# A change to a kernel

A Trainium2 kernel in raw Bass. Each change is traced through the code before it is run; then its result is given, and at the end why.

## The inputs

From the reference program:

~~~python
D_MODEL = 1024
BATCH = 1
SEQ = 256
DEPTH = 1
D_MIX = D_MODEL
ATTN_HEADS = 8
HEAD_DIM = 64
D_ATTN = ATTN_HEADS * HEAD_DIM
CONV_GROUPS = 8
D_CONV = D_MIX - D_ATTN
CONV_WIDTH = 3
IDX_HEADS = 8
IDX_DIM = 64
MAX_TOPK = 256
Q_BLOCK = 128
PEER_HEADS = 8
PEER_KEYS = 128
PEER_EXPERTS = PEER_KEYS * PEER_KEYS
PEER_HALF = 128
PEER_QDIM = 2 * PEER_HALF
PEER_TOPK = 16
EPS = 1e-6
SPLITS = [D_ATTN, D_ATTN, D_ATTN, D_CONV, D_CONV, D_CONV, IDX_HEADS * IDX_DIM, IDX_DIM, IDX_HEADS]
D_IN = sum(SPLITS)
DEPTH_2 = 2
N_Q_HEADS = 8
N_KV_HEADS = 2
ATTN_WIDTH = N_Q_HEADS * HEAD_DIM
KV_WIDTH = N_KV_HEADS * HEAD_DIM
WINDOW = 128
ATTN_BLOCK = 128
GMLP_GROUPS = 4
GMLP_GROUP_DIM = 128
GMLP_WIDTH = GMLP_GROUPS * GMLP_GROUP_DIM
CHUNK = 128
SPLITS_2 = (ATTN_WIDTH, KV_WIDTH, KV_WIDTH, ATTN_WIDTH,
          GMLP_WIDTH, GMLP_WIDTH, GMLP_WIDTH, D_MODEL, D_MODEL)
IN_WIDTH = sum(SPLITS_2)
ALPHA = (2 * DEPTH_2) ** 0.25
BETA = (8 * DEPTH_2) ** -0.25
LN_EPS = 1e-5
def setup_inputs(seed=0):
    out = dict(first_inputs(seed))
    for name, value in second_inputs(seed + 1).items():
        if name != "x":
            out[name + "_2"] = value
    return out
def setup_inputs(seed=0):
    import zlib
    import numpy as np
    out = dict(_drawn_inputs(seed))
    spreads = {}
    factors = {'norm2_w': 3.552,
     'q_norm_w': 8.0,
     'k_norm_w': 8.0,
     'conv_b': 8.0,
     'attn_out_norm_w': 4.049,
     'conv_out_norm_w': 4.512,
     'b_in_2': 8.0,
     'attn_sinks_2': 58.396,
     'gmlp_ln_g_2': 64.0,
     'gmlp_ln_b_2': 64.0,
     'b_spatial_2': 29.177,
     'b_out_2': 3.041}
    for name, (base, spread) in spreads.items():
        noise = np.random.default_rng([zlib.crc32(name.encode()), seed]).standard_normal(out[name].shape)
        drawn = base * np.exp(spread * noise) if base else spread * noise
        out[name] = __import__('jax').numpy.asarray(drawn.astype(out[name].dtype))
    for name, factor in factors.items():
        out[name] = (out[name] * factor).astype(out[name].dtype)
    return out
~~~

## The kernel

This version passes the check below. Parts that the changes do not touch are left out, as marked.

~~~python
from collections import namedtuple
from contextlib import ExitStack
import concourse.bass as bass
from concourse import mybir
ALU = mybir.AluOpType
ACT = mybir.ActivationFunctionType
AX = mybir.AxisListType.X
F32 = mybir.dt.float32
F32R = mybir.dt.float32r
I32 = mybir.dt.int32
U32 = mybir.dt.uint32
P = 128
T = 256
NT = T // P
D = 1024
KC = D // P
HEADS, DH = 8, 64
HC = HEADS * DH // P
TOPK = 64
IDX_SCALE = (64 ** -0.5) * (8 ** -0.5)
ATT_SCALE = DH ** -0.5
EXPERT_HEADS, KEYS, PICKS = 8, 128, 16
LAYERS = 2
ALPHA = (2 * LAYERS) ** 0.25
RMS_EPS, LN_EPS = 1e-6, 1e-5
LOW = -3.0e38
MASKED = -1.0e30
RING = 4
PRING = 4
WUNIT = KC * 256
WPIECE = KC * P
ADA_RING = 5
ADA_TILES = 6 * D // P
ROWS = 8
V_AHEAD = 9
N1W, N2W, B_ADA, CONV_W, CONV_B, ATT_W, CNV_W, Q_W, K_W, COLS = 0, 8, 16, 64, 76, 80, 84, 88, 89, 90
BQ, BK, BUG, BZG, BZA, BGA, BGG, BOUT, LNG, LNB, LCOLS = 0, 4, 5, 9, 13, 17, 25, 33, 41, 49, 57
RV, RVG, RSP, LROWS = 0, 128, 640, 1152
def halves(name, n=512, chunks=KC, width=256):
    return [(name, at, min(width, n - at), chunks) for at in range(0, n, width)]
UNITS_1 = halves("iq") + [("idx", 0, 136, KC)]
for name in ("q", "k", "v", "cc", "cx", "cb"):
    UNITS_1 += halves(name)
UNITS_1 += halves("out", D)
MIX_UNITS = len(UNITS_1)
def queries_of(h):
    return ("wq", h * 2 * KEYS, 2 * KEYS, KC)
def keys_of(h):
    return ("sub", h * 2 * KEYS, 4 * KEYS, 1)
PARKED = (2, 3, 4)
UNITS_1 += [queries_of(0), queries_of(1), keys_of(0), keys_of(2), queries_of(5), queries_of(6), keys_of(4), keys_of(6), queries_of(7)]
UNITS_2 = halves("q") + [("k", 0, P, KC), ("v", 0, P, KC)] + halves("vg") + halves("ug") + halves("zg") + halves("za") + \
    halves("ga", D) + halves("gg", D) + halves("ba", D, HC) + halves("bg", D, HC) + halves("out", D)
# ... lines 54 to 56 left out
def pieces(units):
    out, place = [], 0
    for n, (name, at, width, chunks) in enumerate(units):
        for j in range(width // P):
            out.append(Piece(n, j * P, chunks, place))
            place += 1
        place += name == "idx"
    return out, -(-place // PRING) * PRING
ADA_AFTER = {3: range(16, 21), 6: (21, 22), 7: (23, 24), 8: (25, 26), 9: (27, 28), 18: range(29, 34), 22: range(40, 48)}
ADA_AFTER_PARKED = range(34, 40)
# ... lines 67 to 70 left out
LO_2 = "p" + "d" * 37 + "p" * 20 + "d" * 4
assert len(LO_1) == len(PIECES_1) and len(LO_2) == len(PIECES_2)
def starts(units):
    at = [0]
    for _, _, width, chunks in units:
        at.append(at[-1] + width * chunks)
    return at
AT_1, AT_2 = starts(ALL_UNITS_1), starts(UNITS_2)
EARLY_HEADS = (5, 6, 8)
ROUTE_STEPS = 24
LAYER_STEPS = 32
assert N2 % RING == 0
def head1(h):
    return 2 * (h % 4) + h // 4
class Chain:
    def __init__(self, eng, sem, spare=None):
        self.eng, self.sem, self.base, self.n, self.spare = eng, sem, 0, 0, spare
    def mark(self, ins):
        self.n += 1
        ins.then_inc(self.sem, 1)
    def wait(self, back=0):
        self.eng.wait_ge(self.sem, self.base + self.n - back)
        if self.spare is not None:
            self.eng.sem_inc(self.spare)
    def link(self, ins):
        self.mark(ins)
        self.wait()
    def enter(self, i, per):
        self.start = self.base + self.n
        self.base, self.n, self.per = i * per + self.start, 0, per
    def leave(self, trips):
        assert self.n == self.per, (self.n, self.per)
        self.base, self.n, self.spare = self.start + trips * self.per, 0, None
def build(nc, a, out):
    ctx = ExitStack()
    with ctx:
        def sb(name, shape, dt=F32):
            return ctx.enter_context(nc.sbuf_tensor(name, shape, dt))
        def sem(name):
            return ctx.enter_context(nc.semaphore(name))
# ... lines 111 to 115 left out
        rows = sb("rows", [P, 2 * ROWS, D])
        xT = sb("xT", [P, KC, T])
        hT = sb("hT", [P, KC, T])
        work = sb("work", [P, 8192])
# ... lines 120 to 127 left out
        ident = sb("ident", [P, P])
# ... lines 129 to 143 left out
            def __init__(self, ap, at=0):
                self.ap, self.at = ap, at
            def take(self, n):
                self.at += n
                assert self.at <= self.ap.shape[1]
                return self.ap[:, self.at - n:self.at]
# ... lines 150 to 176 left out
        diag = w3.take(PICKS * P).rearrange("p (j q) -> p j q", q=P)
# ... lines 178 to 187 left out
        picked = w3.take(2 * PICKS).rearrange("p (s k) -> p s k", s=2)
        expert = [w3.take(PICKS).bitcast(I32) for _ in range(2)]
        negtop = w3.take(1)
        gate = w3.take(PICKS)
        gate_sum = w3.take(1)
        gate_inv = w3.take(1)
        dots = w3.take(PICKS)
        act_dots = w3.take(PICKS)
        weight = w3.take(PICKS)
# ... lines 197 to 223 left out
        def full(ap):
            return ap.bitcast(F32)
        pj = ctx.enter_context(nc.psum_tensor("pj", [P, 2, 512], F32))
        aux = ctx.enter_context(nc.psum_tensor("aux", [P, 6, 512], F32))
        h2_tok = [pj[:, :, :].rearrange("p b n -> p (b n)"), aux[:, 0:2, :].rearrange("p b n -> p (b n)")]
# ... lines 229 to 254 left out
        def at(l, per, k):
            return k if l is None else l * per + k
# ... lines 257 to 264 left out
        s_taken, routed, gate_exp, dots_act, diag_ready = (
            sem("s_taken"), sem("routed"), sem("gate_exp"), sem("dots_act"), sem("diag_ready"))
        u_loaded = [sem(f"u_loaded{s}") for s in range(ROWS)]
        v_loaded = [sem(f"v_loaded{s}") for s in range(ROWS)]
        u_used, v_used = sem("u_used"), sem("v_used")
# ... lines 270 to 283 left out
        def seats(banks):
            out, m = [], 0
            for b, n in enumerate(banks):
                out += [(b, j, m, m + n) for j in range(n)]
                m += n
            return out
        SEATS_1, SEATS_2 = seats(BANKS_1), seats(BANKS_2)
        assert len(SEATS_1) == M1 and len(SEATS_2) == M2
        def chunk_out(m, l=None, width=T):
            b, j, _, _ = (SEATS_1 if l is None else SEATS_2)[m]
            return pj[:, b % 2, j * T:j * T + width]
        def chunk_wait(eng, m, l=None):
            if l is None:
                eng.wait_ge(proj, SEATS_1[m][3])
            else:
                eng.wait_ge(proj, l * M2 + (M1 + SEATS_2[m][3]))
        def done(units, token_major):
            n, out = 0, []
            for name, at, width, _ in units:
                for j in range(width // P):
                    if name not in token_major:
                        n += 1
                        out.append(n)
                    else:
                        n += NT if at and j == 0 else 0
                        out.append(n if at else n + 1)
                n += name == "idx"
            return out
# ... lines 312 to 316 left out
        def bank_free(pe, m, l=None):
            own, at_ = (OWN_1, SEATS_1) if l is None else (OWN_2, SEATS_2)
            b, j, first, _ = at_[m]
            if j == 0 and b >= 2:
                last = at_[first - 1][2]
                who = own[last - 1]
                n = own[:last].count(who)
                taken_ = {"a": taken_act, "d": taken_dve}[who]
                if l is None:
                    pe.wait_ge(taken_, n)
                else:
                    pe.wait_ge(taken_, l * {"a": A2, "d": D2}[who] + {"a": A1, "d": D1}[who] + n)
        def w_wait(eng, n, l=None):
            if l is None:
                eng.wait_ge(w_loaded[n % RING], 16 * (n // RING + 1))
            else:
                eng.wait_ge(w_loaded[(N1 + n) % RING], l * (16 * N2 // RING) + 16 * ((N1 + n) // RING + 1))
        def w_slot(n, l=None):
            _, _, width, chunks = (UNITS_1 if l is None else UNITS_2)[n]
            s = n % RING if l is None else (N1 + n) % RING
            return wring[:, s, 0:chunks * width].rearrange("p (k n) -> p k n", n=width)
        def parts(n, l=None):
            piece = (PIECES_1 if l is None else PIECES_2)[n]
            return [z[:, piece.place % PRING, 0:piece.chunks * P].rearrange("p (k n) -> p k n", n=P) for z in (whi, wlo)]
        def part_pairs(n):
            def at_(k, l):
                s = (PIECES_1 if l is None else PIECES_2)[n].place % PRING
                return [z[:, s:s + 2, k * P:(k + 1) * P] for z in (whi, wlo)]
            return at_
        def piece_of_unit(n, l=None):
            piece = (PIECES_1 if l is None else PIECES_2)[n]
            return w_slot(piece.unit, l)[:, :, piece.column:piece.column + P]
        def split_hi(eng, n, l=None):
# ... lines 350 to 358 left out
            elif l is not None:
                last = [k for k, z in enumerate(plan) if z.place <= plan[n].place - PRING + span][-1]
                eng.wait_ge(proj, l * M2 + (M1 + DONE_2[last] - M2))
            if l is None or HI_2[n] == "a":
                nc.scalar.copy(parts(n, l)[0], piece_of_unit(n, l)).then_inc(w_hi["a"], 1)
# ... lines 364 to 366 left out
        def split_lo(eng, who, n, l=None):
            assert (LO_1 if l is None else LO_2)[n] == who
            if l is None:
                eng.wait_ge(w_hi["a"], n + 1)
            else:
                by = HI_2[n]
                eng.wait_ge(w_hi[by], l * HI_2.count(by) + ((len(LO_1) if by == "a" else 0) + HI_2[:n + 1].count(by)))
            hi, lo = parts(n, l)
            eng.tensor_tensor(lo, piece_of_unit(n, l), full(hi), ALU.subtract).then_inc(w_lo[who], 1)
        def split_wait(eng, n, l=None):
            if l is None:
                eng.wait_ge(w_lo[LO_1[n]], LO_1[:n + 1].count(LO_1[n]))
            else:
                who = LO_2[n]
                eng.wait_ge(w_lo[who], l * LO_2.count(who) + (LO_1.count(who) + LO_2[:n + 1].count(who)))
        def last_piece(u, plan):
            return max(n for n, z in enumerate(plan) if z.unit == u)
        def q1(h, t):
            return qn[64 * (h // 4):64 * (h // 4) + 64, h % 4, t * P:(t + 1) * P]
        def k1(h, s):
            return kn[64 * (h // 4):64 * (h // 4) + 64, h % 4, 0:s]
        def q2(h, t):
            return qT[64 * (h // 4):64 * (h // 4) + 64, h % 4, t * P:(t + 1) * P]
        def k2(h, s):
            return kT[64 * (h // 4):64 * (h // 4) + 64, 0:s]
        def probs(buf, t, h):
            s = (t + 1) * P
            return buf[t][:, h * s:(h + 1) * s]
        def probs_T(buf, t, s):
            return buf[t][:, s * HEADS * P:(s + 1) * HEADS * P].rearrange("p (h q) -> p h q", q=P)
        def logit_bank(t, h):
            return aux[:, h // 4, (h % 4) * P:(h % 4 + 1) * P] if t == 0 else \
                aux[:, 2 + h // 2, (h % 2) * T:(h % 2 + 1) * T]
        block = ctx.enter_context(nc.Block())
        @block.sync
        def _(sp):
            sp.dma_start(xT[:, :, :], a["xT"].rearrange("c p t -> p c t")).then_inc(x_loaded, 16)
            def load_ada(n):
                if n >= ADA_RING:
                    sp.wait_ge(ada_used, n - ADA_RING + 1)
                sp.dma_start(ada[:, n % ADA_RING, :], a["w_ada"][n]).then_inc(ada_loaded[n % ADA_RING], 16)
            for n in range(2 * KC):
                load_ada(n)
            for n, (name, at, width, chunks) in enumerate(UNITS_1):
                if n >= RING:
# ... lines 412 to 418 left out
                    else:
                        sp.wait_ge(expert_scores, UNITS_1[was][1] // (2 * KEYS) + 2)
                sp.dma_start(wring[:, n % RING, 0:width * chunks], a["w1"][:, AT_1[n]:AT_1[n + 1]]).then_inc(w_loaded[n % RING], 16)
                for k in ADA_AFTER.get(n, ()):
                    load_ada(k)
                if n == MIX_UNITS - 1:
# ... lines 425 to 427 left out
                    for k in ADA_AFTER_PARKED:
                        load_ada(k)
            sp.wait_ge(queries, 2 * EXPERT_HEADS)
            sp.wait_ge(expert_scores, EXPERT_HEADS)
            sp.wait_ge(v_loaded[ROWS - 1], 16 * NT * EXPERT_HEADS * PICKS // ROWS)
            with sp.Fori(0, LAYERS) as l:
                for n, (name, at, width, chunks) in enumerate(UNITS_2):
                    slot = (N1 + n) % RING
                    if n >= RING:
                        last = last_piece(n - RING, PIECES_2)
                        if last and PIECES_2[last - 1].unit == n - RING and LO_2[last - 1] != LO_2[last]:
                            split_wait(sp, last - 1, l)
                            sp.sem_inc(sp_spare)
                        split_wait(sp, last, l)
                    else:
                        k = last_piece(n - RING + N2, PIECES_2)
# ... lines 444 to 451 left out
        def _(pool):
# ... lines 453 to 456 left out
            pool.memset(ones[:, :], 1.0).then_inc(const_ready, 1)
            pool.memset(zeros[:, 0:1], 0.0).then_inc(u_used, ROWS)
            pool.memset(zeros[:, 1:], 0.0).then_inc(v_used, ROWS)
            pool.memset(mean[:, :], 1.0 / D).then_inc(const_ready, 1)
            chain.link(pool.memset(ident[:, :], 0.0))
            pool.affine_select(out=ident[:, :], in_=ident[:, :], compare_op=ALU.not_equal, fill=1.0, base=0,
                               pattern=[[-1, P]], channel_multiplier=1).then_inc(const_ready, 1)
            chain.link(pool.memset(blk[:, :], 1.0))
            pool.affine_select(out=blk[:, 0:DH], in_=blk[:, 0:DH], compare_op=ALU.is_ge, fill=0.0, base=DH - 1,
                               pattern=[[0, DH]], channel_multiplier=-1).then_inc(const_ready, 1)
# ... lines 467 to 479 left out
            pool.wait_ge(par_loaded, 48)
            pool.affine_select(out=wsT[:, :, :], in_=wsT[:, :, :], compare_op=ALU.is_ge, fill=0.0, base=0,
                               pattern=[[0, LAYERS * 4], [1, P]], channel_multiplier=-1).then_inc(const_ready, 1)
            base = 4 + 2 + 4 + 4 + NT
            for c in range(HC):
                pool.wait_ge(taken_act, base + 4 + c + 1)
                pool.tensor_tensor(u[:, c, 2:], u[:, c, 2:], cc[:, c, :], ALU.mult).then_inc(u_ready, 1)
            def gather(which, par, i, j):
                table, at, loaded, used = (a["peer_u"], 0, u_loaded, u_used) if which == "u" else (a["peer_v"], ROWS, v_loaded, v_used)
                if which == "v" and j < 2 * len(PARKED):
                    pool.wait_ge(queries, 2 * PARKED[j // 2] + 2)
                pool.wait_ge(used, i * (2 * PICKS) + (par * PICKS + j + 1))
                pool.sem_inc(spare)
                pool.indirect_dma_start(
                    out=rows[:, at + j % ROWS, :], out_offset=None, in_=table,
                    in_offset=bass.IndirectOffsetOnAxis(ap=expert[par % 2][:, j:j + 1], axis=0)) \
                    .then_inc(loaded[j % ROWS], 16)
            def picked_rows(par, i, more=True):
                for j in range(V_AHEAD):
                    gather("v", par, i, j)
                if more:
                    pool.wait_ge(routed, 2 * i + (par + 2))
                    pool.sem_inc(spare)
                for k in range(PICKS):
                    if V_AHEAD + k < PICKS:
                        gather("v", par, i, V_AHEAD + k)
                    if more:
                        gather("u", par + 1, i, k)
            pool.wait_ge(routed, 1)
            for j in range(PICKS):
                gather("u", 0, 0, j)
            pairs = NT * EXPERT_HEADS // 2
            with pool.Fori(0, pairs - 1) as i:
                for par in range(2):
                    picked_rows(par, i)
            picked_rows(0, pairs - 1)
            picked_rows(1, pairs - 1, more=False)
            pool.wait_ge(s_taken, NT * EXPERT_HEADS)
            pool.iota(distance, pattern=[[-1, T]], base=P, channel_multiplier=1).then_inc(bias_iota, 1)
            pool.wait_ge(bias_lin, HEADS)
            chain.link(pool.affine_select(out=bias8[:, :, :], in_=bias8[:, :, :], compare_op=ALU.is_ge, fill=MASKED,
                                          base=P, pattern=[[0, HEADS], [-1, T]], channel_multiplier=1))
            pool.affine_select(out=bias8[:, :, :], in_=bias8[:, :, :], compare_op=ALU.is_ge, fill=MASKED,
                               base=-1, pattern=[[0, HEADS], [1, T]], channel_multiplier=-1).then_inc(bias_ready, 1)
            with pool.Fori(0, LAYERS) as l:
                split_hi(pool, 0, l)
                split_lo(pool, "p", 0, l)
# ... lines 527 to 538 left out
        def _(act):
# ... lines 540 to 551 left out
            def round_to(n, l=None):
                for k in range(rounded[0], n):
                    if l is None or HI_2[k] == "a":
                        split_hi(act, k, l)
                rounded[0] = n
# ... lines 557 to 567 left out
            def take(dst, func=ACT.Copy, l=None, width=T, sq_to=None, **kw):
                m = taken[0]
                taken[0] += 1
                chunk_wait(act, m, l)
                if sq_to is not None:
                    nc.scalar.activation(sq_to, chunk_out(m, l, width), ACT.Square).then_inc(qk_sq, 1)
                nc.scalar.activation(dst, chunk_out(m, l, width), func, **kw).then_inc(taken_act, 1)
# ... lines 575 to 593 left out
            def qk_root(n):
                for b in range(2):
                    act.wait_ge(qk_sum, 2 * n + b + 1)
                    nc.scalar.activation(sq[:, 4 * n + 2 * b:4 * n + 2 * b + 2, :].rearrange("p c t -> p (c t)"),
                                         aux[:, 2 * n + b, :], ACT.Sqrt, bias=eps[:, 0:1], scale=1.0 / DH).then_inc(qk_std, 1)
# ... lines 599 to 607 left out
            def exps(s, buf, t, l=None):
                act.wait_ge(s["negmax"], at(l, NT, t + 1))
                for h in range(HEADS):
                    nc.scalar.activation(probs(buf, t, h), probs(buf, t, h), ACT.Exp, bias=smax[:, t, h:h + 1],
                                         accum_out=ssum[:, t, h:h + 1]).then_inc(s["probs"], 1)
            def p_out(s, buf, t, l=None):
                for k in range(t + 1):
                    for hh in range(2):
                        b = 2 * t + 2 * k + hh
                        act.wait_ge(s["p_turned"], at(l, 6, b + 1))
                        nc.scalar.copy(probs_T(buf, t, k)[:, 4 * hh:4 * hh + 4, :].rearrange("p h q -> p (h q)"), aux[:, b, :]) \
                            .then_inc(s["p_out"], 1)
# ... lines 620 to 655 left out
                    round_to(c + 34)
            act.wait_ge(sums, 2)
            nc.scalar.activation(rstd[:, :], aux[:, 5, 0:T], ACT.Sqrt, bias=eps[:, 0:1], scale=1.0 / D).then_inc(std_ready, 1)
            for c in range(KC):
                act.wait_ge(h_scaled, KC + c + 1)
                nc.scalar.activation(hT[:, c, :], hT[:, c, :], ACT.Identity, bias=mod[:, 3 * KC + c:3 * KC + c + 1]).then_inc(h_ready, 1)
            def next_head(g):
                nc.scalar.copy(s_cur[:, :, :].rearrange("p s k -> p (s k)"),
                               s_all[:, bass.ds(g, 1), :].rearrange("p o k -> p (o k)")).then_inc(s_taken, 1)
            def scored(lo, hi):
                for h in range(lo, hi):
                    for s in range(2):
                        act.wait_ge(queries, 2 * h + s + 1)
                        if h >= 2:
                            act.wait_ge(expert_scores, h - 1)
                        nc.scalar.copy(pq[:, h % 2, s, :], aux[:, 4 + s, 0:T]).then_inc(queries_out, 1)
                    act.wait_ge(expert_scores, h + 1)
                    nc.scalar.copy(s_all[:, h::EXPERT_HEADS, :], aux[:, h % 2, :].rearrange("p (n k) -> p n k", n=NT)).then_inc(scores_out, 1)
            def gates(t, par, i, last=False):
                g = t * EXPERT_HEADS + par
                act.wait_ge(routed, 2 * i + (g + 1))
                nc.scalar.activation(gate, top, ACT.Exp, bias=negtop, accum_out=gate_sum).then_inc(gate_exp, 1)
                if not last:
                    next_head(2 * i + (g + 1))
                act.wait_ge(u_used, i * (2 * PICKS) + ((g + 1) * PICKS + ROWS))
                nc.scalar.activation(act_dots, dots, ACT.Gelu_apprx_tanh).then_inc(dots_act, 1)
            def sums_out(t):
                act.wait_ge(v_used, (t + 1) * EXPERT_HEADS * PICKS + ROWS)
                if t:
                    act.wait_ge(peer_turned, 2 * t)
                for b in range(2):
                    nc.scalar.copy(peer_tok[:, b * 512:(b + 1) * 512], aux[:, 2 + 2 * t + b, :]).then_inc(peer_out, 1)
            scored(0, 1)
            act.wait_ge(scores_out, 1)
            next_head(0)
            scored(1, EARLY_HEADS[0])
            act.wait_ge(scores_out, EARLY_HEADS[0])
            gates(0, 0, 0)
            scored(EARLY_HEADS[0], EARLY_HEADS[1])
            gates(0, 1, 0)
            scored(EARLY_HEADS[1], EARLY_HEADS[2])
            act.wait_ge(scores_out, EXPERT_HEADS)
            with act.Fori(1, EXPERT_HEADS // 2) as i:
                for par in range(2):
                    gates(0, par, i)
            sums_out(0)
            with act.Fori(0, EXPERT_HEADS // 2 - 1) as i:
                for par in range(2):
                    gates(1, par, i)
            for par in range(2):
                gates(1, par, EXPERT_HEADS // 2 - 1, last=par == 1)
            sums_out(1)
            act.wait_ge(u_used, NT * EXPERT_HEADS * PICKS + ROWS)
            act.dma_start(brow.rearrange("o l n -> o (l n)"), a["brow"]).then_inc(late_loaded, 16)
            act.wait_ge(s_taken, NT * EXPERT_HEADS)
            act.dma_start(lnv.rearrange("p l k f -> p (l k f)"),
                          a["lnv"].partition_broadcast(P).rearrange("p o d -> p (o d)")).then_inc(late_loaded, 16)
            def input_hi(l):
                for c in range(KC):
                    act.wait_ge(x_ready, l * KC + (c + 1))
                    nc.scalar.copy(xh[:, c, :], xT[:, c, :]).then_inc(xh_ready, 1)
            input_hi(0)
            with act.Fori(0, LAYERS) as l:
                taken[0] = 0
                def col(n):
                    return lcol[:, bass.ds(l, 1), n:n + 1].rearrange("p o n -> p (o n)")
# ... lines 722 to 798 left out
        def _(pe):
# ... lines 800 to 802 left out
            def next_pieces(n, l=None):
                first = piece[0]
                piece[0] += n
                for k in range(first, first + n):
                    split_wait(pe, k, l)
                return first
            def by_parts(o, w, x, start=True, stop=True):
                mm(o, w[0], x[0], start=start, stop=False)
                mm(o, w[0], x[1], start=False, stop=False)
                return mm(o, w[1], x[0], start=False, stop=stop)
            def input_parts(ready, count, at=0):
                seen = set()
                def chunk_parts(k):
                    if k not in seen:
                        pe.wait_ge(ready, count(k))
                        seen.add(k)
                    return xh[:, at + k, :], xl[:, at + k, :]
                return chunk_parts
            def whole(x, n, l=None):
                for _ in range(n):
                    hi, lo = parts(next_pieces(1, l), l)
                    chunks = hi.shape[1]
                    m = chunk[0]
                    chunk[0] += 1
                    bank_free(pe, m, l)
                    for k in range(chunks):
                        ins = by_parts(chunk_out(m, l), (hi[:, k, :], lo[:, k, :]), x(k), k == 0, k == chunks - 1)
                    ins.then_inc(proj, 1)
# ... lines 831 to 873 left out
            def qk_sums(n):
                pe.wait_ge(qk_sq, 4 * n + 4)
                pe.wait_ge(idx_relu, 2 + 2 * n)
                for b in range(2):
                    mm(aux[:, 2 * n + b, :], blk[:, :], sq[:, 4 * n + 2 * b:4 * n + 2 * b + 2, :].rearrange("p c t -> p (c t)"),
                       start=True, stop=True).then_inc(qk_sum, 1)
            qk_sums(0)
            token_major(h_in)
            qk_sums(1)
            whole(h_in, 4)
            def logits(s, q, k, l=None):
                for t in range(NT):
                    for h in range(HEADS):
                        ins = mm(logit_bank(t, h), q(h, t), k(h, (t + 1) * P), start=True, stop=True)
                        if h % (4 >> t) == (4 >> t) - 1:
                            ins.then_inc(s["logits"], 1)
            def turn_p(s, buf, l=None):
                for t in range(NT):
                    pe.wait_ge(s["probs"], at(l, NT * HEADS, (t + 1) * HEADS))
                    for k in range(t + 1):
                        for h in range(HEADS):
                            b = 2 * t + 2 * k + h // 4
                            ins = nc.tensor.transpose(aux[:, b, (h % 4) * P:(h % 4 + 1) * P], probs(buf, t, h)[:, k * P:(k + 1) * P], ident[:, :])
                            if h % 4 == 3:
                                ins.then_inc(s["p_turned"], 1)
            def sum_v(s, buf, v, l=None):
                for t in range(NT):
                    pe.wait_ge(s["p_out"], at(l, 6, 2 if t == 0 else 6))
                    for h in range(HEADS):
                        for k in range(t + 1):
                            ins = mm(aux[:, t, h * DH:(h + 1) * DH], probs_T(buf, t, k)[:, h, :], v(h, k), start=(k == 0), stop=(k == t))
                    ins.then_inc(s["summed"], 1)
            def turn_y(s, y, l=None):
                for t in range(NT):
                    pe.wait_ge(s["y_ready"], at(l, NT, t + 1))
                    for c in range(HC):
                        ins = nc.tensor.transpose(aux[:, 2 + t, c * P:(c + 1) * P], y[:, t, c * P:(c + 1) * P], ident[:, :])
                    ins.then_inc(s["y_turned"], 1)
# ... lines 912 to 930 left out
            def turn_h2(t):
                for c in range(KC):
                    ins = nc.tensor.transpose(h2_tok[t][:, c * P:(c + 1) * P], hT[:, c, t * P:(t + 1) * P], ident[:, :])
                ins.then_inc(h2_turned, 1)
# ... lines 935 to 962 left out
            def zero_sums(t):
                for b in range(2):
                    mm(aux[:, 2 + 2 * t + b, :], zeros[:, :], hT[:, 0:2, :].rearrange("p c t -> p (c t)"),
                       start=True, stop=False, skip_group_check=True)
            def sum_rows(t, par, i):
                g = t * EXPERT_HEADS + par
                pe.wait_ge(diag_ready, 2 * i + (g + 1))
                for j in range(PICKS):
                    pe.wait_ge(v_loaded[j % ROWS], i * 64 + 16 * (2 * g + j // ROWS + 1))
                    for b in range(2):
                        ins = mm(aux[:, 2 + 2 * t + b, :], diag[:, j, :], rows[:, ROWS + j % ROWS, b * 512:(b + 1) * 512],
                                 start=False, stop=False, skip_group_check=True)
                    ins.then_inc(v_used, 1)
            def turn_sums(t):
                for b in range(2):
                    pe.wait_ge(peer_out, 2 * t + b + 1)
                    for c in range(4):
                        ins = nc.tensor.transpose(h2_tok[t][:, (4 * b + c) * P:(4 * b + c + 1) * P],
                                                  peer_tok[:, (4 * b + c) * P:(4 * b + c + 1) * P], ident[:, :])
                    ins.then_inc(peer_turned, 1)
# ... lines 983 to 990 left out
            score_heads(EARLY_HEADS[1], EARLY_HEADS[2])
            pe.wait_ge(scores_out, EXPERT_HEADS)
            turn_h2(1)
            with pe.Fori(1, EXPERT_HEADS // 2) as i:
# ... lines 995 to 1005 left out
                def bias_row(n, width):
                    return brow[:, bass.ds(l, 1), n:n + width].rearrange("o l n -> o (l n)")
# ... lines 1008 to 1054 left out
        def _(dve):
# ... lines 1056 to 1058 left out
            def ada_dots(lo, hi):
                for n in range(lo, hi):
                    dve.wait_ge(ada_loaded[n % ADA_RING], 16 * (n // ADA_RING + 1))
                    tile = ada[:, n % ADA_RING, :]
                    v.tensor_tensor_reduce(tile, tile, cbc, 1.0, 0.0, ALU.mult, ALU.add, mod[:, n:n + 1]).then_inc(ada_used, 1)
            def ada_bias(lo, hi):
                dve.wait_ge(ada_used, hi)
                chain.link(v.tensor_tensor(mod[:, lo:hi], mod[:, lo:hi], cols[:, B_ADA + lo:B_ADA + hi], ALU.add))
            def ada_tiles(lo, hi):
                ada_dots(lo, hi)
                ada_bias(lo, hi)
            def part(n):
                return mod[:, n * KC:(n + 1) * KC]
            def norm(n, weight, scale):
                chain.link(v.tensor_scalar(gain[:, :], part(scale), 1.0, None, ALU.add))
                chain.link(v.tensor_tensor(gain[:, :], gain[:, :], cols[:, weight:weight + KC], ALU.mult))
                dve.wait_ge(std_ready, n + 1)
                chain.link(v.reciprocal(rstd[:, :], rstd[:, :]))
                for c in range(KC):
                    v.scalar_tensor_tensor(hT[:, c, :], xT[:, c, :], gain[:, c:c + 1], rstd[:, :], ALU.mult, ALU.mult).then_inc(h_scaled, 1)
# ... lines 1079 to 1121 left out
            def mask_logits(s, buf, bias, t, l=None):
                for h in range(HEADS):
                    dve.wait_ge(s["logits"], at(l, 6, 2 * t + h // (4 >> t) + 1))
                    if l is not None:
                        dve.sem_inc(spare)
                    chain.mark(v.tensor_tensor_reduce(probs(buf, t, h), logit_bank(t, h), bias(t, h), ATT_SCALE, LOW,
                                                      ALU.add, ALU.max, smax[:, t, h:h + 1]))
                chain.wait()
            lowered = [LO_1.count("p")]
            def low_to(n, l=None):
                for k in range(lowered[0], n):
                    split_lo(dve, "d", k, l)
                lowered[0] = n
# ... lines 1135 to 1141 left out
            def over_sums(s, y, t, l=None):
                chain.link(v.reciprocal(ssum[:, t, :], ssum[:, t, :]))
                dve.wait_ge(s["summed"], at(l, NT, t + 1))
                return v.tensor_tensor(y[:, t, :].rearrange("p (h d) -> p h d", d=DH),
                                       aux[:, t, :].rearrange("p (h d) -> p h d", d=DH),
                                       ssum[:, t, :].unsqueeze(2).broadcast_to([P, HEADS, DH]), ALU.mult)
            for c in range(HC):
                dve.wait_ge(u_ready, c + 1)
                chain.mark(v.tensor_scalar(cc[:, c, :], u[:, c, 2:T + 2], cols[:, CONV_W + 2 * HC + c:CONV_W + 2 * HC + c + 1],
                                           cols[:, CONV_B + c:CONV_B + c + 1], ALU.mult, ALU.add))
            for tap in (1, 0):
                for c in range(HC):
                    chain.wait(back=HC - 1)
                    chain.mark(v.scalar_tensor_tensor(cc[:, c, :], u[:, c, tap:T + tap], cols[:, CONV_W + tap * HC + c:CONV_W + tap * HC + c + 1],
                                                      cc[:, c, :], ALU.mult, ALU.add))
            low_to(31)
            base = 4 + 2 + 4 + 4 + NT
# ... lines 1159 to 1164 left out
            for t in range(NT):
                dve.wait_ge(att1["probs"], (t + 1) * HEADS)
                chain.link(over_sums(att1, ytok, t))
                v.tensor_tensor_reduce(p_buf[t][:, 0:512], ytok[:, t, :], ytok[:, t, :], 1.0, 0.0, ALU.mult, ALU.add,
                                       ystat[:, t, 0:1]).then_inc(att1["y_sq"], 1)
            for t in range(NT):
                dve.wait_ge(att1["y_std"], t + 1)
                chain.link(v.reciprocal(ystat[:, t, 1:2], ystat[:, t, 1:2]))
                v.tensor_scalar(ytok[:, t, :], ytok[:, t, :], ystat[:, t, 1:2], None, ALU.mult).then_inc(att1["y_ready"], 1)
            dve.wait_ge(conv_std, 1)
            chain.link(v.reciprocal(rstd[:, :], rstd[:, :]))
            for c in range(HC):
                v.scalar_tensor_tensor(cc[:, c, :], cc[:, c, :], cols[:, CNV_W + c:CNV_W + c + 1], rstd[:, :], ALU.mult, ALU.mult) \
# ... lines 1178 to 1187 left out
            for c in range(KC):
# ... lines 1189 to 1191 left out
                chunk_wait(dve, m)
                v.scalar_tensor_tensor(xT[:, c, :], chunk_out(m), mod[:, 2 * KC + c:2 * KC + c + 1], xT[:, c, :], ALU.mult, ALU.add) \
                    .then_inc(taken_dve, 1)
                ada_dots(late + c, late + c + 1)
            ada_bias(3 * KC, 5 * KC)
            dve.wait_ge(taken_dve, KC)
            norm(1, N2W, 4)
            ada_tiles(5 * KC, 6 * KC)
            def flat2(ap):
                return ap.rearrange("p s k -> p (s k)")
            def top16(*lists):
                n = len(lists)
                for half in range(2):
                    hs = slice(8 * half, 8 * half + 8)
                    for k, (src, rest, values, index) in enumerate(lists):
                        if half:
                            chain.wait(back=2 * (n - 1) - k)
                        chain.mark(v.max(values[:, hs], rest if half else src))
                    for k, (src, rest, values, index) in enumerate(lists):
                        chain.wait(back=n - 1 + (k if half == 0 else 0))
                        chain.mark(v.max_index(index[:, hs], values[:, hs], rest if half else src))
                        if half == 0:
                            chain.mark(v.match_replace(rest, values[:, hs], src, LOW))
                chain.wait()
            def route(par, i, g):
                dve.wait_ge(s_taken, 2 * i + (g + 1))
                dve.sem_inc(spare)
                top16(*[(s_cur[:, s, :], s_left[:, s, :], half_top[:, s, :], half_idx[:, s, :]) for s in range(2)])
                chain.link(v.tensor_tensor(combo.rearrange("p (k n) -> p k n", n=PICKS),
                                           half_top[:, 0, :].unsqueeze(2).broadcast_to([P, PICKS, PICKS]),
                                           half_top[:, 1, :].unsqueeze(1).broadcast_to([P, PICKS, PICKS]), ALU.add))
                top16((combo, combo_left, top, pos))
                chain.mark(v.tensor_scalar(negtop, top[:, 0:1], -1.0, None, ALU.mult))
                chain.mark(v.tensor_scalar(place[:, 0, :], pos, 4, None, ALU.logical_shift_right))
                chain.link(v.tensor_scalar(place[:, 1, :], pos, PICKS - 1, None, ALU.bitwise_and))
                rows_ = hit.rearrange("p s k n -> p (s k) n")
                chain.link(v.tensor_tensor(rows_, count16[:, :].unsqueeze(1).broadcast_to([P, 2 * PICKS, PICKS]),
                                           flat2(place).unsqueeze(2).broadcast_to([P, 2 * PICKS, PICKS]), ALU.is_equal))
                chain.link(v.tensor_tensor(hit, hit, half_idx.unsqueeze(2).broadcast_to([P, 2, PICKS, PICKS]), ALU.mult))
                chain.link(v.tensor_reduce(flat2(picked), rows_, AX, ALU.add))
                v.scalar_tensor_tensor(expert[par], picked[:, 0, :], float(KEYS), picked[:, 1, :], ALU.mult, ALU.add).then_inc(routed, 1)
            for t in range(NT):
                dve.wait_ge(h2_turned, t + 1)
                with dve.Fori(0, EXPERT_HEADS // 2) as i:
                    chain.enter(i, 2 * ROUTE_STEPS)
                    chain.spare = spare
                    for par in range(2):
                        g = t * EXPERT_HEADS + par
                        route(par, i, g)
                        for j in range(PICKS):
                            dve.wait_ge(u_loaded[j % ROWS], i * 64 + 16 * (2 * g + j // ROWS + 1))
                            row = rows[:, j % ROWS, :]
                            v.tensor_tensor_reduce(row, row, h2_tok[t], 1.0, 0.0, ALU.mult, ALU.add, dots[:, j:j + 1]).then_inc(u_used, 1)
                        dve.wait_ge(gate_exp, 2 * i + (g + 1))
                        chain.link(v.reciprocal(gate_inv, gate_sum))
                        dve.wait_ge(dots_act, 2 * i + (g + 1))
                        chain.link(v.scalar_tensor_tensor(weight, act_dots, gate_inv, gate, ALU.mult, ALU.mult))
                        dve.wait_ge(v_used, i * (2 * PICKS) + (g * PICKS + ROWS))
                        v.tensor_tensor(diag, ident[:, :].unsqueeze(1).broadcast_to([P, PICKS, P]),
                                        weight.unsqueeze(2).broadcast_to([P, PICKS, P]), ALU.mult).then_inc(diag_ready, 1)
                chain.leave(EXPERT_HEADS // 2)
            def join(t, b):
                dve.wait_ge(peer_turned, 2 * t + b + 1)
                for c in range(4 * b, 4 * b + 4):
                    x = xT[:, c, t * P:(t + 1) * P]
                    ins = v.scalar_tensor_tensor(x, h2_tok[t][:, c * P:(c + 1) * P], mod[:, 5 * KC + c:5 * KC + c + 1], x, ALU.mult, ALU.add)
                    if t:
                        ins.then_inc(x_ready, 1)
            for b in range(2):
                join(0, b)
            dve.wait_ge(bias_iota, 1)
            for h in range(HEADS):
                v.tensor_scalar(bias8[:, h, :], distance, -(2.0 ** -(h + 1)) / ATT_SCALE, None, ALU.mult).then_inc(bias_lin, 1)
            for b in range(2):
                join(1, b)
            with dve.Fori(0, LAYERS) as l:
                chain.enter(l, LAYER_STEPS)
                chain.spare = spare
                def taken(n):
                    dve.wait_ge(taken_act, l * A2 + (A1 + n))
                def col(n):
                    return lcol[:, bass.ds(l, 1), n:n + 1].rearrange("p o n -> p (o n)")
                lowered[0] = 1
                def merged_low(c):
                    dve.wait_ge(merged_hi, l * KC + (c + 1))
                    v.tensor_tensor(xl[:, c, :], sga[:, c, :], full(xh[:, c, :]), ALU.subtract).then_inc(merged_split, 1)
# ... lines 1278 to 1282 left out
                for t in range(NT):
                    taken(6 + t + 1)
                    chain.link(v.bn_stats(bn[:, t, :], vg[:, t, :]))
                    v.bn_aggr(mv[:, t, :], bn[:, t, :]).then_inc(vn_stat, 1)
                low_to(14, l)
                dve.wait_ge(bias_ready, 1)
                for t in range(NT):
                    mask_logits(att2, p2_buf, lambda t, h: bias8[:, h, (NT - 1 - t) * P:], t, l)
                    sk = sink[:, bass.ds(l, 1), :].rearrange("p o h -> p (o h)")
                    chain.link(v.tensor_tensor(smax[:, t, :], smax[:, t, :], sk, ALU.max))
                    v.tensor_scalar(smax[:, t, :], smax[:, t, :], -1.0, None, ALU.mult).then_inc(att2["negmax"], 1)
                    dve.wait_ge(att2["negmax"], l * NT + (t + 1))
                    v.tensor_tensor(ssink[:, t, :], smax[:, t, :], sk, ALU.add).then_inc(att2["sink_in"], 1)
                    low_to(16 + 2 * t, l)
                low_to(26, l)
                for t in range(NT):
                    dve.wait_ge(att2["sink_exp"], l * NT + (t + 1))
                    chain.link(v.tensor_tensor(ssum[:, t, :], ssum[:, t, :], ssink[:, t, :], ALU.add))
                    over_sums(att2, ytok2, t, l).then_inc(att2["y_ready"], 1)
                low_to(28, l)
                for t in range(NT):
                    dve.wait_ge(vn_std, l * NT + (t + 1))
                    chain.link(v.reciprocal(mv[:, t, 1:2], mv[:, t, 1:2]))
                    chain.link(v.tensor_scalar(vg[:, t, :], vg[:, t, :], mv[:, t, 0:1], mv[:, t, 1:2], ALU.subtract, ALU.mult))
                    chain.link(v.tensor_tensor(vg[:, t, :], vg[:, t, :], lnv[:, bass.ds(l, 1), 0, :].rearrange("p o f -> p (o f)"), ALU.mult))
                    v.tensor_tensor(vg[:, t, :], vg[:, t, :], lnv[:, bass.ds(l, 1), 1, :].rearrange("p o f -> p (o f)"), ALU.add) \
                        .then_inc(vn_ready, 1)
                taken(8 + 8)
                chain.link(v.tensor_tensor(ug.rearrange("p c t -> p (c t)"), ug.rearrange("p c t -> p (c t)"), zg.rearrange("p c t -> p (c t)"), ALU.mult))
                low_to(32, l)
                taken(8 + 12)
# ... lines 1314 to 1328 left out
                for c in range(2 * KC):
# ... lines 1330 to 1333 left out
                    if c >= KC:
                        dve.wait_ge(taken_dve, l * D2 + (D1 + c + 1))
                        v.tensor_tensor(sga[:, c % KC, :], sga[:, c % KC, :], gate_, ALU.add).then_inc(gated, 1)
                    if KC + 2 <= c < KC + 2 + HC:
                        merged_low(c - KC - 2)
# ... lines 1339 to 1341 left out
                for c in range(KC):
# ... lines 1343 to 1346 left out
                    chunk_wait(dve, m, l)
                    v.scalar_tensor_tensor(res[:, c, :], chunk_out(m, l), col(BOUT + c), xb[:, c, :], ALU.add, ALU.add).then_inc(taken_dve, 1)
                dve.wait_ge(means, l + 1)
                for c in range(KC):
# ... lines 1351 to 1356 left out
def kernel(**inputs):
# ... lines 1358 to 1361 left out
    def units(plan, w):
        out = []
        for name, at, width, chunks in plan:
            z = w[name][:, at:at + width]
            out.append(z.reshape(chunks, P, width).transpose(1, 0, 2).reshape(P, chunks * width))
        return np.concatenate(out, 1)
    def col(z):
        return z.reshape(-1, P).T
# ... lines 1370 to 1376 left out
    def cut(z, n, width):
        return z[..., at2[n]:at2[n] + width]
# ... lines 1379 to 1404 left out
    for name, z in arrays.items():
        arrays[name] = z = np.ascontiguousarray(z)
        aps[name] = nc.dram_tensor("in_" + name, z.shape, mybir.dt.from_np(z.dtype), kind="ExternalInput").ap()
    out = nc.dram_tensor("out_T", (KC, P, T), F32, kind="ExternalOutput").ap()
# ... lines 1409 to 1412 left out
~~~

## The check

Each version is built for the chip and then run in the instruction-level simulator with its race detector on. The run must end, and the outputs must be finite and agree with the reference within bounds. A version can fail by a data race, a semaphore race, a deadlock, NaN or inf, wrong values, a read of memory that it has not written, or a refusal by the build. The simulator fills memory that was never written with NaN and refuses most reads of bytes that still belong to an earlier tile.

## Change 1, to the kernel above

~~~diff
--- before.py
+++ after.py
@@ -32,7 +32,8 @@
 ADA_RING = 5
 ADA_TILES = 6 * D // P
 ROWS = 8
-V_AHEAD = 9
+U_LEAD = 3
+ROUTE_AT = 4
 N1W, N2W, B_ADA, CONV_W, CONV_B, ATT_W, CNV_W, Q_W, K_W, COLS = 0, 8, 16, 64, 76, 80, 84, 88, 89, 90
 BQ, BK, BUG, BZG, BZA, BGA, BGG, BOUT, LNG, LNB, LCOLS = 0, 4, 5, 9, 13, 17, 25, 33, 41, 49, 57
 RV, RVG, RSP, LROWS = 0, 128, 640, 1152
@@ -495,16 +496,16 @@
                     in_offset=bass.IndirectOffsetOnAxis(ap=expert[par % 2][:, j:j + 1], axis=0)) \
                     .then_inc(loaded[j % ROWS], 16)
             def picked_rows(par, i, more=True):
-                for j in range(V_AHEAD):
+                for j in range(ROWS):
                     gather("v", par, i, j)
                 if more:
                     pool.wait_ge(routed, 2 * i + (par + 2))
                     pool.sem_inc(spare)
                 for k in range(PICKS):
-                    if V_AHEAD + k < PICKS:
-                        gather("v", par, i, V_AHEAD + k)
                     if more:
                         gather("u", par + 1, i, k)
+                    if 0 <= k - U_LEAD + 1 < PICKS - ROWS:
+                        gather("v", par, i, ROWS + k - U_LEAD + 1)
             pool.wait_ge(routed, 1)
             for j in range(PICKS):
                 gather("u", 0, 0, j)
@@ -671,9 +672,12 @@
                         nc.scalar.copy(pq[:, h % 2, s, :], aux[:, 4 + s, 0:T]).then_inc(queries_out, 1)
                     act.wait_ge(expert_scores, h + 1)
                     nc.scalar.copy(s_all[:, h::EXPERT_HEADS, :], aux[:, h % 2, :].rearrange("p (n k) -> p n k", n=NT)).then_inc(scores_out, 1)
-            def gates(t, par, i, last=False):
+            def gates(t, par, i, first=False, last=False):
                 g = t * EXPERT_HEADS + par
-                act.wait_ge(routed, 2 * i + (g + 1))
+                if first:
+                    act.wait_ge(routed, 1)
+                else:
+                    act.wait_ge(diag_ready, 2 * i + g)
                 nc.scalar.activation(gate, top, ACT.Exp, bias=negtop, accum_out=gate_sum).then_inc(gate_exp, 1)
                 if not last:
                     next_head(2 * i + (g + 1))
@@ -690,7 +694,7 @@
             next_head(0)
             scored(1, EARLY_HEADS[0])
             act.wait_ge(scores_out, EARLY_HEADS[0])
-            gates(0, 0, 0)
+            gates(0, 0, 0, first=True)
             scored(EARLY_HEADS[0], EARLY_HEADS[1])
             gates(0, 1, 0)
             scored(EARLY_HEADS[1], EARLY_HEADS[2])
@@ -1213,7 +1217,7 @@
                         if half == 0:
                             chain.mark(v.match_replace(rest, values[:, hs], src, LOW))
                 chain.wait()
-            def route(par, i, g):
+            def route(i, g):
                 dve.wait_ge(s_taken, 2 * i + (g + 1))
                 dve.sem_inc(spare)
                 top16(*[(s_cur[:, s, :], s_left[:, s, :], half_top[:, s, :], half_idx[:, s, :]) for s in range(2)])
@@ -1229,27 +1233,34 @@
                                            flat2(place).unsqueeze(2).broadcast_to([P, 2 * PICKS, PICKS]), ALU.is_equal))
                 chain.link(v.tensor_tensor(hit, hit, half_idx.unsqueeze(2).broadcast_to([P, 2, PICKS, PICKS]), ALU.mult))
                 chain.link(v.tensor_reduce(flat2(picked), rows_, AX, ALU.add))
-                v.scalar_tensor_tensor(expert[par], picked[:, 0, :], float(KEYS), picked[:, 1, :], ALU.mult, ALU.add).then_inc(routed, 1)
+                v.scalar_tensor_tensor(expert[g % 2], picked[:, 0, :], float(KEYS), picked[:, 1, :], ALU.mult, ALU.add).then_inc(routed, 1)
+            def picked_head(t, par, i, more=True):
+                g = t * EXPERT_HEADS + par
+                for j in range(PICKS):
+                    if more and j == ROUTE_AT:
+                        route(i, g + 1)
+                    dve.wait_ge(u_loaded[j % ROWS], i * 64 + 16 * (2 * g + j // ROWS + 1))
+                    row = rows[:, j % ROWS, :]
+                    v.tensor_tensor_reduce(row, row, h2_tok[t], 1.0, 0.0, ALU.mult, ALU.add, dots[:, j:j + 1]).then_inc(u_used, 1)
+                dve.wait_ge(gate_exp, 2 * i + (g + 1))
+                chain.link(v.reciprocal(gate_inv, gate_sum))
+                dve.wait_ge(dots_act, 2 * i + (g + 1))
+                chain.link(v.scalar_tensor_tensor(weight, act_dots, gate_inv, gate, ALU.mult, ALU.mult))
+                dve.wait_ge(v_used, i * (2 * PICKS) + (g * PICKS + ROWS))
+                v.tensor_tensor(diag, ident[:, :].unsqueeze(1).broadcast_to([P, PICKS, P]),
+                                weight.unsqueeze(2).broadcast_to([P, PICKS, P]), ALU.mult).then_inc(diag_ready, 1)
+            route(0, 0)
             for t in range(NT):
                 dve.wait_ge(h2_turned, t + 1)
-                with dve.Fori(0, EXPERT_HEADS // 2) as i:
+                trips = EXPERT_HEADS // 2 - (t == NT - 1)
+                with dve.Fori(0, trips) as i:
                     chain.enter(i, 2 * ROUTE_STEPS)
                     chain.spare = spare
                     for par in range(2):
-                        g = t * EXPERT_HEADS + par
-                        route(par, i, g)
-                        for j in range(PICKS):
-                            dve.wait_ge(u_loaded[j % ROWS], i * 64 + 16 * (2 * g + j // ROWS + 1))
-                            row = rows[:, j % ROWS, :]
-                            v.tensor_tensor_reduce(row, row, h2_tok[t], 1.0, 0.0, ALU.mult, ALU.add, dots[:, j:j + 1]).then_inc(u_used, 1)
-                        dve.wait_ge(gate_exp, 2 * i + (g + 1))
-                        chain.link(v.reciprocal(gate_inv, gate_sum))
-                        dve.wait_ge(dots_act, 2 * i + (g + 1))
-                        chain.link(v.scalar_tensor_tensor(weight, act_dots, gate_inv, gate, ALU.mult, ALU.mult))
-                        dve.wait_ge(v_used, i * (2 * PICKS) + (g * PICKS + ROWS))
-                        v.tensor_tensor(diag, ident[:, :].unsqueeze(1).broadcast_to([P, PICKS, P]),
-                                        weight.unsqueeze(2).broadcast_to([P, PICKS, P]), ALU.mult).then_inc(diag_ready, 1)
-                chain.leave(EXPERT_HEADS // 2)
+                        picked_head(t, par, i)
+                chain.leave(trips)
+            for par in range(2):
+                picked_head(NT - 1, par, EXPERT_HEADS // 2 - 1, more=par == 0)
             def join(t, b):
                 dve.wait_ge(peer_turned, 2 * t + b + 1)
                 for c in range(4 * b, 4 * b + 4):
~~~

### Trace

1. The diff, hunk by hunk.
- Constants: `V_AHEAD` goes; `U_LEAD = 3` and `ROUTE_AT = 4` come.
- Pool `picked_rows`: 8 v gathers come before the `routed` wait instead of 9. The remaining 8 are interleaved behind the u gathers. Touches `rows`, `expert`, `u_used`, `v_used`, `u_loaded`, `v_loaded`.
- ACT `gates`: the wait becomes `diag_ready >= 2*i + g`, or `routed >= 1` for the first head.
- The first call gets `first=True`.
- DVE `route(i, g)` loses `par` and writes `expert[g % 2]`.
- DVE loop: `route(0, 0)` is hoisted. Each head runs 4 dots, then `route` of the next head, then 12 dots. The loop of t=1 has 3 trips, and two heads follow it unrolled.

Below, H is the head number 2*i+g, from 0 to 15.

2. Chain counts. `route` marks 10 (two-list `top16`) + 1 + 5 + 3 + 3 = 22, and the two gate links make 24 = ROUTE_STEPS. A loop trip holds two heads with one route each, 48 = `2 * ROUTE_STEPS`, so `leave` asserts true. The hoisted route adds 22 before `enter`, which takes `start = base + n`. The tail adds 24 and 2 on an integer base. The counts agree.

3. Route coverage. t=0 trips i=0..3 run heads 0..7 and routes 1..8. t=1 trips i=0..2 run heads 8..13 and routes 9..14. The tail with i=3, g=8 is head 14; `route(3, 9)` waits `s_taken >= 6+10 = 16`, and sixteen `next_head` calls exist. Head 15 has `more=False`. The head 14 dot at j=0 waits 192+16*17 = 464 = 29 loads of 16, which is right for 28 earlier loads in that slot.

4. Can `next_head` overwrite `s_cur` while route(H) reads it? gates(H) waits `diag_ready >= H`, the diag of head H-1, issued on DVE after route(H). The Trainium skill's PSUM page calls the VectorE queue strict FIFO, and route's own chain waits force its reads of `s_cur` to finish before its last instruction is issued. For H=0, `routed >= 1` does the job. `gate` and `gate_sum` are read by head H-1's reciprocal and weight, which are linked ahead of that diag. This closes.

5. Can route(H+1) overwrite `top` and `negtop` before gates(H) has read them? Route(H+1) waits `s_taken >= H+2`, raised by the `next_head` that stands behind the Exp on ACT's FIFO. The values match: gates(0) raises `s_taken` to 2, and route(1) waits 2. `gate_sum` is still read only after `gate_exp`. `dots` is rewritten by head H+1 only after `dots_act` of H was awaited. Closed.

6. Deadlock on the first heads? Head 0: dots 0..3 need u(0,0..3), issued after `routed >= 1`. Route(1) needs gates(0)'s `next_head`, which precedes its `u_used` wait for 24. Pool then sees `routed` 2.
In `picked_rows` of head 0, v(0,0..7) go first, then u(1,0), u(1,1), u(1,2), v(0,8), u(1,3), v(0,9), and so on. v(0,15) comes after u(1,9), because k-2 = 7 at k=9.
u(1,9) waits `u_used >= 16+9+1 = 26`; 8 initial + 16 leaves dots (1,0) and (1,1). These precede route(2), so v(0,15) does not depend on route(2). Middle heads behave likewise. The last `picked_rows` has `more=False` and issues v 8..15 at k=2..9. `score_heads` is partly left out, so its interleaving with `sum_rows` is not checked; the printed lines show no cycle.

7. Hoisting `route(0, 0)` ahead of `h2_turned >= 1`: the route reads `s_cur` and `w3` scratch, with no h2 read. It still waits `s_taken >= 1`. Dots still follow the h2 wait. The `w3` layout is partly left out and is not guessed at.

8. The `expert` buffers. There are two: `expert = [... for _ in range(2)]`. Route(H+1) writes `expert[(H+1) % 2]`, the buffer of head H-1. Who still reads that? Both u and v gathers of head H-1 take `ap=expert[par % 2][:, j:j + 1]` as offsets. The u gathers of H-1 are finished, since its dots waited for them. Are the v gathers of H-1?

9. Take H=1, where route(2) writes `expert[0]`. Before it, DVE has passed: diag(0), which waited `v_used >= 0*16 + 8`, met by the memset alone; then u_loaded for u(1,0..3). By step 6's Pool order, u(1,3) is issued after v(0,8) but before v(0,9). So the u_loaded waits cover v(0,0..8), at most. Gathers v(0,9..15) may still be ahead on Pool.

10. Could another wait cover them? Route(2) waits `s_taken >= 3` from gates(1), which waits `diag_ready >= 1` and, earlier on ACT, `u_used` 24 from gates(0). Those are DVE's own increments. None comes from `v_used` or `v_loaded` for v(0,9..15). The chain waits inside the route are also DVE's own.
In the other direction, v(0,9) waits `v_used >= 10`: 8 initial + 2, PE having consumed v(0,0) and v(0,1) after diag(0). v(0,15) waits 16. Nothing holds route(2) for them, nor them for route(2).

11. What the old order supplied: route(H+1) came after head H's diag, which waits `v_used >= H*16 + 8`, that is, all 16 v rows of H-1 consumed. The move to j == 4 of head H puts the write ahead of that wait. The only remaining wait before the write is the one in head H-1's diag, which covers heads up to H-2.

12. Middle trip, H=6: route(7) writes `expert[1]` while v(5,9..15) read it. The v_used wait passed so far is 5*16+8 = 88, which covers heads 0..4. The same gap. Tail, H=14: route(15) writes `expert[1]` while v(13,9..15) may be unissued; `v_used` 13*16+8 = 216 covers heads up to 12. A gather that goes late would also fetch head H+1's expert rows for head H-1's weights.

13. Is the overlap likely in time? Route(2) is some twenty small Vector steps. The seven v gathers alternate with u gathers on one Pool queue, each v also waiting for PE to free a slot, and the DMA page puts the SWDGE first byte near 1 µs. Overlap is plausible, and the missing order exists on every schedule.

14. Forecast: the semaphore counts, the `top`/`gate` handoff and progress hold. The `expert` buffer is rewritten by Vector with nothing ordering it after seven of the previous-but-one head's v gathers. A data race on `expert` in SBUF should be reported first; wrong rows would be its consequence.

Verdict before the run: it fails with a data race (chance of passing: 10 in 100).

### Result

The version failed with a data race.

~~~text
RaceCondition: Single-core race (core 0)
WRITE(work) without proper synchronization with prior op READ(work) that updates v_loaded1 to 96, but this WRITE only waited on v_loaded1 >= 80.
Prior Instruction I-754 :  PL DMACopy out=[dt.float32@rows_set+9216:[[16384, 128], [1, 1024]]] in=[dt.float32@in_peer_v_set:[[1024, 16384], [1, 1024]], dt.int32@work_set+3753:[[8192, 128], [1, 1]], R[Pool_last_index_752]] queue=qPoolDynamic mode=Copy oob_is_err=True cce_op=AluOpType.bypass single_packet=False ant_dge_precooked=False  update:S[v_loaded1]+=16
Current Instruction I-7170 : DVE TensorScalarPtr out=[dt.int32@work_set+3744:[[8192, 128], [1, 16]]] in=[dt.float32@work_set+3712:[[8192, 128], [1, 16]], 128, dt.float32@work_set+3728:[[8192, 128], [1, 16]]] op0=AluOpType.mult reverse0=False op1=AluOpType.add reverse1=False apply_transpose=False is_tensor_scalar_addr=False is_scalar_tensor_tensor=True is_tensor_tensor_scan=False negate_second_output=False  update:S[routed]++1
~~~

## Trying a fix

Steps 8 to 12 found this: `v_loaded1` 96 is v(2,9), read at 3744+9; the write of `expert[0]` raising `routed` is route(4), covered only to 80. It needs all 16 rows of head 2 consumed, so `route` must await `v_used` before that write.

~~~diff
--- before.py
+++ after.py
@@ -1234,4 +1234,6 @@
                 chain.link(v.tensor_tensor(hit, hit, half_idx.unsqueeze(2).broadcast_to([P, 2, PICKS, PICKS]), ALU.mult))
                 chain.link(v.tensor_reduce(flat2(picked), rows_, AX, ALU.add))
+                if g:
+                    dve.wait_ge(v_used, i * (2 * PICKS) + ((g - 1) * PICKS + ROWS))
                 v.scalar_tensor_tensor(expert[g % 2], picked[:, 0, :], float(KEYS), picked[:, 1, :], ALU.mult, ALU.add).then_inc(routed, 1)
             def picked_head(t, par, i, more=True):
~~~

For route(H+1) the count is 16*H+8: every row of head H-1 loaded and used. Progress holds: v(H-1,15) follows u(H,9), which needs two dots of head H, and four precede the route. Head 0's left-out place on PE likely stays safe, since u(1,k) already depended on its sums. The chain gains no mark. A second hidden fault, or one from hoisting `route(0, 0)` over unseen layout, is the remaining risk. Chance of passing: 86 in 100.

The patched version passed the check.

The run confirms progress and the values with the added wait; the patched version was not run on a chip. The patch cures the fault and keeps the early route. "It needs all 16 rows of head 2 consumed" is too strong: the index reads need only be over. It gives up overlap of the `expert` write with those sums. The wait could also stand at the start of `route`. The forecast guessed at PE's left-out order.

## Why change 1 failed

An index buffer may be rewritten only once every gather that takes its offsets from it has finished reading. The rule comes from the code and the message; the Trainium skill's overview page calls unsynced concurrent access a real hazard. Before the change, the diag's `v_used` wait stood between the last such gather and the next write. A chip could be harmed: a late gather would take another head's rows.

The trace in hindsight. The forecast was right, by the true cause. Steps 8 to 11 decided it: the `expert` buffer, the Pool order and the lost `v_used` wait.

Step 11 is false in "The only remaining wait before the write is the one in head H-1's diag": `s_taken` and `u_loaded` waits also stand before it. The `u_loaded` wait for u(H,3) comes after Pool has issued v(H-1,8), which waited `v_used` (H-1)*16+9, one row of head H-1. The gap of v(H-1,9..15) stays.

Step 6's progress rests partly on left-out `score_heads`, and step 7 on a left-out layout. The pass supports both for the patched version, while no run of this version to its end is shown. The message names a gather of head 2, so the example of step 9, head 0, was not shown by the run; left-out order on PE likely covers it. Step 10's "Nothing holds route(2) for them" is therefore not established: gates(1) stands behind `scored(EARLY_HEADS[0], EARLY_HEADS[1])`, and the place of that scoring beside head 0's sums on PE is left out.

To carry over. When a producer of a double-buffered index list is moved earlier in an overlapped loop, list the waits it used to follow, and check that one still covers the last DMA reading the buffer's previous contents.
